# Two-layer trunk with three token mixers and a gated feed-forward block

A Trainium2 kernel in Tile, and a series of changes to it. Each change is traced through the code, then its result is given.

The kernel runs two layers over 512 tokens of width 1024: gated token mixers, then a feed-forward block whose 24 hidden tiles are worked in three chunks of eight. Weights arrive as units listed in `plan`; `unit()` hands them out in that order while `split_to` and `dma_to` keep splits and loads ahead, and each product in `f_mm`, `t_block` and `q_mm` is three matmuls over high and low parts. Five pairs of hidden tiles per layer go through `quads`, which uses seven block products, four of them over the sums of `x_sums`; each `q_mm` call fills one whole PSUM bank in two column halves under at most one `start`. The Trainium skill, on its page "PSUM — Partial Sum Buffer", states that such a first matmul clears the written bits of the whole bank but not its data, and that a later matmul overwrites where a bit is clear and adds where it is set. Waits are derived from the recorded accesses, and tiles of one tag share that tag's slots in the order of their first writes.

## The inputs

The reference program's inputs, by name, type and shape:

~~~text
x: float32 [1, 512, 1024]
positions: int32 [1, 512]
norm_mix: float32 [2, 1024]
w_in: float32 [2, 1024, 8272]
mlstm_conv_w: float32 [2, 4, 1024]
mlstm_conv_b: float32 [2, 1024]
mlstm_i_bias: float32 [2, 4]
mlstm_f_bias: float32 [2, 4]
mlstm_norm: float32 [2, 512]
rglru_conv_w: float32 [2, 4, 512]
rglru_conv_b: float32 [2, 512]
rglru_w_a: float32 [2, 8, 64, 64]
rglru_b_a: float32 [2, 512]
rglru_w_x: float32 [2, 8, 64, 64]
rglru_b_x: float32 [2, 512]
rglru_lambda: float32 [2, 512]
w_branch: float32 [2, 3, 512, 1024]
w_out: float32 [2, 1024, 1024]
norm_ffn: float32 [2, 1024]
ffn_up: float32 [2, 1024, 6144]
ffn_conv_w: float32 [2, 3, 3072]
ffn_conv_b: float32 [2, 3072]
ffn_down: float32 [2, 3072, 1024]
norm_final: float32 [1024]
~~~

## The kernel

This version passes the check below. Parts that the changes do not touch are left out, as marked.

~~~python
from contextlib import ExitStack, nullcontext
from types import SimpleNamespace
import numpy as np
import concourse.bass as bass
import concourse.tile as tile
from concourse import mybir
from concourse._compat import with_exitstack
F32 = mybir.dt.float32
FR = mybir.dt.float32r
BF = mybir.dt.bfloat16
I32 = mybir.dt.int32
AF = mybir.ActivationFunctionType
ALU = mybir.AluOpType
PSUM = bass.MemoryType.PSUM
P = 128
S = 512
D = 1024
NT = S // P
KD = D // P
DFF = 3072
NH = DFF // P
HC = 8
EPS = 1e-6
NEG = -1.0e30
GONE = -3.0e38
OFF = dict(qk=0, v=1024, o=1536, i=2048, f=2052, rx=2056, rg=2568, aq=3080, ak=3592, av=4104,
           qi=4616, ki=5128, w=5192, ga=5200, gb=6224, gc=7248)
C_MW, C_MB, C_RW, C_RB, C_BA, C_BX, C_LAM, C_FW, C_FB, C_IB, C_FBI, C_MN = 0, 32, 40, 56, 60, 64, 68, 72, 144, 168, 169, 170
NCH = 174
K_ID, K_MQ, K_MS, K_INV = 0, 128, 256, 384
NK = 385
QUADS = {(0, 4), (1, 0), (1, 4), (2, 0), (2, 4)}
SECTIONS = ("mv", "sm", "rx", "qk", "qi", "q", "k", "av", "mo")
@with_exitstack
def tile_trunk(ctx, tc, x, pos, wts, chan, rgw, const, norm_mix, norm_ffn, norm_final, out, depth=2, dbg=None):
    nc = tc.nc
    V, A, T, G = nc.vector, nc.scalar, nc.tensor, nc.gpsimd
    def pool(name, bufs, **kw):
        return ctx.enter_context(tc.tile_pool(name=name, bufs=bufs, **kw))
    one = pool("one", 1)
    wp = pool("wp", 3)
    rawp = pool("rawp", 2)
    slot = pool("slot", 1)
    m1p = pool("m1", 3)
    two = pool("two", 2)
    sml = pool("sml", 2)
    dram = pool("dram", 1, space=bass.MemoryType.DRAM)
    psA = pool("psA", 4, space=PSUM)
    psS = pool("psS", 2, space=PSUM)
    psT = pool("psT", 1, space=PSUM)
    psO = pool("psO", 1, space=PSUM)
    def accA():
        return psA.tile([P, 512], F32, tag="A", name="A")
    def accS():
        return psS.tile([P, 512], F32, tag="s", name="s")
    def accT():
        return psT.tile([P, 512], F32, tag="t", name="t")
    def accO():
        return psO.tile([P, 512], F32, tag="o", name="o")
    def S1(tag, shape=(P, 4, 512), dt=F32):
        return slot.tile(list(shape), dt, tag=tag, name=tag)
    def m1(dt=F32):
        return m1p.tile([P, 512], dt, tag="m1", name="m1")
    def tw(tag, shape=(P, 512), dt=F32):
        return two.tile(list(shape), dt, tag=tag, name=tag)
    xh = one.tile([P, KD, S], FR, name="xh")
    xl = one.tile([P, KD, S], FR, name="xl")
    kst = one.tile([P, NK], F32, name="kst")
    cosT = one.tile([P, S], F32, name="cosT")
    sinT = one.tile([P, S], F32, name="sinT")
    half = one.tile([P, 4], F32, name="half")
    res = {}
    def new_x():
        res["x"] = [S1(g, (P, 2, D)) for g in ("S11", "S12")]
    def X(t, cs=slice(0, D)):
        return res["x"][t // 2][:, t % 2, cs]
    new_x()
    nc.sync.dma_start(out=X(0), in_=x[0:P, :])
    ident = kst[:, K_ID:K_ID + P]
    V.memset(half, -0.5)
    warm = sml.tile([P, 1], F32, tag="rs", name="warm")
    A.activation(out=warm, in_=half[:, 0:1], func=AF.Square)
    wz = S1("S9", (P, 512), BF)
    V.memset(wz, 0.0)
    for _ in range(18):
        T.matmul(accS(), lhsT=wz[:, 0:P], rhs=wz, start=True, stop=True)
    per = wts.shape[0] // depth
    plan = []
    for l in range(depth):
        u = l * per
        ffn = u + per - (NH // HC) * 3 * HC
        plan += [(u + i, None) for i in range(ffn - u)]
        u = ffn
        for c in range(NH // HC):
            for g in range(HC // 2):
                if (c, 2 * g) in QUADS:
                    nxt = [(u + 4 + i, None) for i in range(4)]
                    plan += [(u, o) for o in "abcde"] + nxt[:1] + [(u, o) for o in "fg"] + nxt[1:]
                elif (c, 2 * g - 2) not in QUADS:
                    plan += [(u + i, None) for i in range(4)]
                u += 4
            plan += [(u + i, None) for i in range(HC)]
# ... lines 103 to 106 left out
    def dma_to(n):
        while st["dma"] < min(n, nu):
            i = st["dma"]
            u, op = plan[i]
            if op is None:
                r = rawp.tile([P, 1024], F32, tag="raw", name="raw")
                nc.sync.dma_start(out=r, in_=wts[u])
                raws[i] = r
            elif op in "abcd":
                k = "abcd".index(op)
                if k % 2 == 0:
                    quad[u, k], quad[u, k + 1] = (lambda t: (t[:, 0, :], t[:, 1, :]))(
                        slot.tile([P, 2, 1024], F32, tag=("S8", "S10")[k // 2], name="quad"))
                nc.sync.dma_start(out=quad[u, k], in_=wts[u + k])
            st["dma"] += 1
    def split_to(n):
        while st["spl"] < min(n, nu):
# ... lines 124 to 132 left out
            if i in alt:
                both = slot.tile([P, 2, 1024], FR, tag=alt.pop(i), name="wx")
                h, l = both[:, 0, :], both[:, 1, :]
            else:
                h = wp.tile([P, 1024], FR, tag="wh", name="wh")
                l = wp.tile([P, 1024], FR, tag="wl", name="wl")
            with tc.high_priority():
                if add is not None:
                    V.tensor_tensor(out=r, in0=r, in1=add, op=ALU.add)
                A.activation(out=h, in_=r, func=AF.Copy)
                V.tensor_tensor(out=l, in0=r, in1=h.bitcast(F32), op=ALU.subtract)
            spl[i] = (h, l)
            st["spl"] += 1
    def unit(ahead=3):
        u = st["use"]
        st["use"] += 1
        split_to(u + ahead)
        dma_to(st["spl"] + 2)
        return spl.pop(u)
    def hl_split(ps, h, l):
        a = A.activation(out=h, in_=ps, func=AF.Copy)
        v = V.tensor_tensor(out=l, in0=ps, in1=h.bitcast(F32), op=ALU.subtract)
        return a, v
    def after(ins):
        return tc.issue_after(getattr(ins, "ins", ins))
    streams = []
    def pump():
        st["slot"] += 1
        for g in list(streams):
            if g[1]:
                with tc.high_priority():
                    r = next(g[0], None)
            else:
                r = next(g[0], None)
            if r is None:
                streams.remove(g)
    def run(g, high=True):
        streams.append((g, high))
    def drain():
        while streams:
            pump()
    def steps(fns, wait=0):
        for _ in range(wait):
            yield 1
        for f in fns:
            f()
            yield 1
    def f_mm(ps, w, b_h, b_l, nk):
        wh, wl = w
        n = 3 * nk
        i = 0
        for k in range(nk):
            for a, b in ((wl, b_h), (wh, b_l)):
                T.matmul(ps, lhsT=a[:, k, :], rhs=b[:, k, :], start=(i == 0), stop=False)
                i += 1
                if i == 12 and n > 12:
                    pump()
        for k in range(nk):
            i += 1
            T.matmul(ps, lhsT=wh[:, k, :], rhs=b_h[:, k, :], start=False, stop=(i == n))
        pump()
    def f_group():
        h, l = unit()
        ps = accA()
        f_mm(ps, (h.rearrange("p (k c) -> p k c", c=P), l.rearrange("p (k c) -> p k c", c=P)), xh, xl, KD)
        return ps
    def f_halves(mid):
        ws = [[w.rearrange("p (k c) -> p k c", c=P) for w in unit()] for _ in range(2)]
        ps = [accA(), accA()]
        for n in range(2):
            ts = slice(n * 256, (n + 1) * 256)
            for i, (w, p) in enumerate(zip(ws, ps)):
                f_mm(p[:, ts], w, xh[:, :, ts], xl[:, :, ts], KD)
                if n == 0:
                    mid[i]()
        return ps
    def q_mm(ps, x, start=True):
        h, l = [w.rearrange("p (k c) -> p k c", c=2 * P) for w in unit()]
        for j in (1, 0):
            i = 0
            for k in range(4):
                for a, b in ((l, 0), (h, 1), (h, 0)):
                    i += 1
                    T.matmul(ps[:, j * 256:(j + 1) * 256], lhsT=a[:, k, j * P:(j + 1) * P], rhs=x[b][:, k, :],
                             start=start and j == 1 and i == 1, stop=j == 0 and i == 12,
                             skip_group_check=True)
    def t_block(ps, a_h, a_l, ws, t, start, stop):
        i, n, tt = 0, 6 * len(ws), slice(t * P, (t + 1) * P)
        for k0, h, l in ws:
            for j in range(2):
                for a, b in ((a_h, l), (a_l, h), (a_h, h)):
                    i += 1
                    T.matmul(ps, lhsT=a[k0 + j][:, tt], rhs=b[:, j, :], start=(start and i == 1), stop=(stop and i == n))
                    if i == 12 and n > 12:
                        pump()
    def t_units(k0, n, ahead):
        ws = []
        for u in range(n):
            h, l = unit(ahead)
            ws.append((k0 + 2 * u, h.rearrange("p (k c) -> p k c", c=512), l.rearrange("p (k c) -> p k c", c=512)))
        return ws
    def t_section(a_h, a_l, evac, hook=None, spare=()):
        ps = []
        alt.update({st["use"] + 5 + i: tag for i, tag in enumerate(spare)})
        for half_ in range(2):
            ws = t_units(4 * half_, 2, 3)
            for t in range(NT):
                if half_ == 0:
                    ps.append(accA())
                t_block(ps[t], a_h, a_l, ws, t, half_ == 0, half_ == 1)
                if half_ == 1:
                    evac(t, ps[t])
                elif hook and t in hook:
                    hook[t]()
                pump()
                if half_ and spare and t < 2:
                    split_to(st["use"] + 3 + t)
                    dma_to(st["spl"] + 2)
    def t_whole(a_h, a_l, evac, hook=None):
        ws = t_units(0, 4, 1)
        turned = {}
        for t in range(NT):
            ps = accA()
            with after(turned[t - 2]) if t - 2 in turned else nullcontext():
                t_block(ps, a_h, a_l, ws, t, True, True)
            a, v = evac(t, ps)
            if hook:
                turned[t] = hook(t)
            pump()
            with after(a), after(v):
                split_to(st["use"] + t if 0 < t < 3 else 0)
    XH = [xh[:, k, :] for k in range(KD)]
    XL = [xl[:, k, :] for k in range(KD)]
    class Norm:
        def __init__(self, row, tags, first=False):
            self.tags, self.xn, self.first = tags, {}, first
            self.g = slot.tile([P, D], F32, tag="S8", name="grow")
            (nc.sync if first else nc.scalar).dma_start(out=self.g, in_=row.partition_broadcast(P))
        def rows(self, t, sink=None):
            with tc.high_priority():
                xn = slot.tile([P, D], F32, tag=self.tags[t % len(self.tags)], name="xn")
                ss = sml.tile([P, 2], F32, tag="ss", name="ss")
                rs = sml.tile([P, 1], F32, tag="rs", name="rs")
                lo, hi = slice(0, 512), slice(512, D)
                if self.first and t == 0:
                    V.tensor_tensor_reduce(out=xn[:, lo], in0=X(t, lo), in1=X(t, lo), scale=1.0, scalar=0.0,
                                           op0=ALU.mult, op1=ALU.add, accum_out=ss[:, 0:1])
                else:
                    A.activation(out=xn[:, hi], in_=X(t, lo), func=AF.Square, accum_out=ss[:, 0:1])
                V.tensor_tensor(out=xn[:, lo], in0=X(t, lo), in1=self.g[:, lo], op=ALU.mult)
                A.activation(out=xn[:, hi], in_=X(t, hi), func=AF.Square, accum_out=ss[:, 1:2])
                V.tensor_tensor(out=rs, in0=ss[:, 0:1], in1=ss[:, 1:2], op=ALU.add)
                V.tensor_scalar(out=rs, in0=rs, scalar1=1.0 / D, scalar2=EPS, op0=ALU.mult, op1=ALU.add)
                G.tensor_tensor(out=rs, in0=rs, in1=half[:, 0:1], op=ALU.pow)
                a = A.activation(out=xn[:, lo], in_=xn[:, lo], func=AF.Copy, scale=rs)
# ... lines 288 to 295 left out
            def f():
                xn = self.xn.pop(t)
                with tc.high_priority():
                    for n in range(2):
                        ps = accS()
                        for c in range(4):
                            k = 4 * n + c
                            ins = T.transpose(ps[:, c * P:(c + 1) * P], xn[:, k * P:(k + 1) * P], ident)
                        self.last = hl_split(ps.rearrange("p (c t) -> p c t", c=4), xh[:, 4 * n:4 * n + 4, t * P:(t + 1) * P],
                                             xl[:, 4 * n:4 * n + 4, t * P:(t + 1) * P])
                return ins
            return f
    def to_F(src, t, H, L):
        ps = accT()
        for c in range(4):
            T.transpose(ps[:, c * P:(c + 1) * P], src[:, c * P:(c + 1) * P], ident)
        p3 = ps.rearrange("p (c t) -> p c t", c=4)
        hl_split(p3, H[:, :, t * P:(t + 1) * P], L[:, :, t * P:(t + 1) * P])
    def rope_tables():
# ... lines 315 to 341 left out
        res["cs"] = dram.tile([2, P, S], F32, name="cs")
        for n, tab in enumerate((cosT, sinT)):
            G.dma_start(out=res["cs"][n], in_=tab)
    def conv(ps, ch, cw, cb, ntap, step):
        acc = m1()
        with tc.high_priority():
            A.activation(out=acc, in_=ps, func=AF.Identity, scale=ch[:, cw + (ntap - 1) * step:cw + (ntap - 1) * step + 1],
                         bias=ch[:, cb:cb + 1])
            for d in range(1, ntap):
                j = ntap - 1 - d
                V.scalar_tensor_tensor(out=acc[:, d:], in0=ps[:, :S - d], scalar=ch[:, cw + j * step:cw + j * step + 1],
                                       in1=acc[:, d:], op0=ALU.mult, op1=ALU.add)
        return acc
    def softplus(sp, lam):
        u, w_, q1 = sp[:, 0, :], sp[:, 1, :], sp[:, 2, :]
        V.scalar_tensor_tensor(out=u, in0=lam, scalar=-1.0, in1=lam, op0=ALU.mult, op1=ALU.max)
        A.activation(out=u, in_=u, func=AF.Exp, scale=-1.0)
        V.tensor_scalar(out=w_, in0=u, scalar1=1.0, scalar2=None, op0=ALU.add)
        V.scalar_tensor_tensor(out=u, in0=w_, scalar=-1.0, in1=u, op0=ALU.add, op1=ALU.subtract)
        V.reciprocal(out=q1, in_=w_)
        V.tensor_tensor(out=u, in0=u, in1=q1, op=ALU.mult)
        A.activation(out=w_, in_=w_, func=AF.Ln)
        V.tensor_tensor(out=w_, in0=w_, in1=u, op=ALU.subtract)
    def rope_pair(place):
        for g in range(2):
            pa = f_group()
            pb = f_group()
            dh, dl = [dram.tile([2, 32, 4, S], F32, tag=n, name=n, bufs=2) for n in ("dh", "dl")]
            for half_, (u, v, op) in enumerate(((pa, pb, ALU.subtract), (pb, pa, ALU.add))):
                a, b = m1(), tw("th", dt=FR)
                b32 = b.bitcast(F32)
# ... lines 373 to 383 left out
    for l in range(depth):
        if l == 0:
            res["src"] = x
            nc.scalar.dma_start(out=ident, in_=const[:, K_ID:K_ID + P])
            nrm = Norm(norm_mix[0:1, :], ("S1", "S2"), True)
            nc.scalar.dma_start(out=kst[:, K_ID + P:], in_=const[:, K_ID + P:])
            for t in range(1, NT):
# ... lines 391 to 398 left out
        ch = two.tile([P, NCH], F32, tag="ch", name="ch")
        nc.scalar.dma_start(out=ch, in_=chan[l])
        e = SimpleNamespace()
        F_ = slice(96, 100)
        R_ = slice(64, 68)
        def sec_mv():
            e.mv = S1("S3", (P, NT, 4, 129))
            V.memset(e.mv[:, :, :, 128:129], 1.0)
            def ev(t, ps):
                with tc.high_priority():
                    A.activation(out=e.mv[:, t, :, 0:128], in_=ps.rearrange("p (h d) -> p h d", h=4), func=AF.Copy)
            t_section(XH, XL, ev, mv_post)
        def sec_sm():
# ... lines 412 to 415 left out
            e.ki = one.tile([P, 2, S], FR, tag="ki", name="ki")
            cs = S1("S10", (P, 3, S))
            kf = cs[:, 2, :]
            smF = one.tile([P, S], F32, tag="wk", name="smF")
# ... lines 420 to 425 left out
            def k_turn():
                a, b = m1(), m1()
                for o0, o1, op in ((0, 32, ALU.subtract), (32, 0, ALU.add)):
                    V.tensor_tensor(out=a[o0:o0 + 32], in0=kf[o0:o0 + 32], in1=cs[o0:o0 + 32, 0, :], op=ALU.mult)
                    V.tensor_tensor(out=b[o0:o0 + 32], in0=kf[o1:o1 + 32], in1=cs[o1:o1 + 32, 1, :], op=ALU.mult)
                    V.tensor_tensor(out=a[o0:o0 + 32], in0=a[o0:o0 + 32], in1=b[o0:o0 + 32], op=op)
                hl_split(a[0:64], e.ki[0:64, 0, :], e.ki[0:64, 1, :])
                G.dma_start(out=e.ki[64:128].bitcast(F32), in_=e.ki[0:64].bitcast(F32))
# ... lines 434 to 461 left out
            e.gd = dram.tile([4, S], F32, name="gd")
# ... lines 463 to 465 left out
            def w_turn():
                pw = accT()
                for t in range(NT):
                    T.transpose(pw[:, 32 * t:32 * t + 32], smF[64:96, t * P:(t + 1) * P], kst[64:96, K_ID + 64:K_ID + 96])
                e.wT = one.tile([P, NT, 8], F32, tag="wT", name="wT")
                V.tensor_scalar(out=e.wT, in0=pw[:, 0:128].rearrange("p (t c) -> p t c", c=32)[:, :, 4:12],
                                scalar1=float(np.float32(8.0 ** -0.5)), scalar2=0.125, op0=ALU.mult, op1=ALU.mult)
            def b_turn():
                pw = accT()
                for j in range(10):
                    T.transpose(pw[:, 4 * j:4 * j + 4], e.Br[R_, j * P:(j + 1) * P], kst[R_, K_ID + 64:K_ID + 68])
                for j in range(4):
                    T.transpose(pw[:, 40 + 4 * j:44 + 4 * j], mm[R_, j * P:(j + 1) * P], kst[R_, K_ID + 64:K_ID + 68])
                e.BT = one.tile([P, 14, 4], F32, tag="BT", name="BT")
                V.tensor_copy(out=e.BT, in_=pw[:, 0:56].rearrange("p (b h) -> p b h", h=4))
            run(steps([w_turn, b_turn, k_turn], 8))
        def sec_qi():
            e.qi = [S1("S4", dt=FR), S1("S5", dt=FR)]
            def place(g, dh, dl):
                t = e.qi[g]
                return (t[0:64], dh), (t[64:128], dl)
            rope_pair(place)
        def sec_q():
            e.q = [S1("S7", dt=FR), S1("S11", dt=FR)]
            def place_q(g, dh, dl):
                t = e.q[g]
                return (t[0:64], dh), (t[64:128], dl)
            def place_k(g, dh, dl):
                if not e.k:
                    while not e.mixed:
                        pump()
                    e.k = [S1("S12", dt=FR), S1("S1", dt=FR)]
                    e.kl = [S1("S2", dt=FR), S1("S10", dt=FR)]
                return [(t[r], d) for t, d in ((e.k[g], dh), (e.kl[g], dl)) for r in (slice(0, 64), slice(64, 128))]
            rope_pair(place_q)
            rope_pair(place_k)
        def sec_av():
            e.av = S1("S6")
            def ev(t, ps):
                with tc.high_priority():
                    A.activation(out=e.av[:, t, :], in_=ps, func=AF.Copy)
            t_section(XH, XL, ev)
        def sec_mo():
            e.yaH, e.yaL = S1("S4", dt=FR), S1("S5", dt=FR)
            mn = sml.tile([P, 4], F32, tag="mn", name="mn")
# ... lines 511 to 526 left out
        def g_scores():
            for t in (1, 2, 3):
                W = (t + 1) * P
                while t == 3 and 1 not in e.done:
                    yield 1
                sc = tw("sc")
                for h in range(8):
                    ps = accS()
                    q = e.qi[h // 4][:, h % 4, t * P:(t + 1) * P]
                    T.matmul(ps[:, :W], lhsT=q, rhs=e.ki[:, 0, :W], start=True, stop=False)
                    T.matmul(ps[:, :W], lhsT=q, rhs=e.ki[:, 1, :W], start=False, stop=True)
                    r = tw("g1")
                    A.activation(out=r[:, :W], in_=ps[:, :W], func=AF.Relu)
# ... lines 540 to 549 left out
        def g_topk():
            for _ in range(3):
                while not e.todo or (e.todo[0][0] > 1 and not e.gated):
                    yield 1
                t, sc = e.todo.pop(0)
                W = (t + 1) * P
                wk = one.tile([P, S], F32, tag="wk", name="wk")
                src = sc
                for i in range(16):
                    m8 = sml.tile([P, 8], F32, tag="m8", name="m8")
                    if i == 0 and t > 1:
                        with after(e.gated):
                            V.max(out=m8, in_=src[:, :W])
# ... lines 563 to 568 left out
                bt = one.tile([P, W], BF, tag=f"bias{t}", name="bias")
# ... lines 570 to 574 left out
        def sec_qk():
            e.qkF = [S1("S1"), S1("S2")]
            for c in range(8):
                ps = f_group()
                acc = conv(ps, ch, C_MW + c, C_MB + c, 4, 8)
                th = tw("th")
                A.activation(out=th, in_=acc, func=AF.Tanh, scale=0.5)
                V.scalar_tensor_tensor(out=e.qkF[c // 4][:, c % 4, :], in0=th, scalar=1.0, in1=acc, op0=ALU.add,
                                       op1=ALU.mult)
        def g_mlstm():
# ... lines 585 to 587 left out
            def num(h, tb, SD):
                po = accO()
                for sb in range(tb + 1):
                    T.matmul(po[:, 0:129], lhsT=SD[:, sb * P:(sb + 1) * P], rhs=e.mv[:, sb, h, :],
                             start=(sb == 0), stop=(sb == tb))
                dd = sml.tile([P, 1], F32, tag="dd", name="dd")
                V.tensor_scalar(out=dd, in0=po[:, 128:129], scalar1=e.BT[:, 10 + tb, h:h + 1], scalar2=None, op0=ALU.max)
                V.scalar_tensor_tensor(out=dd, in0=po[:, 128:129], scalar=-1.0, in1=dd, op0=ALU.mult, op1=ALU.max)
                rc = sml.tile([P, 1], F32, tag="rc", name="rc")
                V.reciprocal(out=rc, in_=dd)
                A.activation(out=e.hn[:, tb, h * P:(h + 1) * P], in_=po[:, 0:128], func=AF.Identity, scale=rc)
            def spread(h):
                mb = tw("g3")
                G.dma_start(out=mb, in_=e.gd[h:h + 1, :].partition_broadcast(P))
                return mb
# ... lines 603 to 605 left out
            for h in range(4):
                mb = nxt
                for tb in range(NT):
                    if tb == 2 and h < 3:
                        nxt = spread(h + 1)
                    ts = slice(tb * P, (tb + 1) * P)
                    W = (tb + 1) * P
                    Dt = tw("D")
                    dm = two.tile([P, P], F32, tag="dmb", name="dmb")
# ... lines 615 to 622 left out
                    for sb in range(tb + 1):
                        T.matmul(ps[:, sb * P:(sb + 1) * P], lhsT=e.qkF[1][:, h, sb * P:(sb + 1) * P],
                                 rhs=e.qkF[0][:, h, ts], start=True, stop=True)
                    SD = tw("g2")
                    V.scalar_tensor_tensor(out=SD[:, :W], in0=ps[:, :W], scalar=cq, in1=Dt[:, :W], op0=ALU.mult,
# ... lines 628 to 632 left out
            num(*prev)
            e.mixed = True
            for tb in range(4):
                bs = sml.tile([P, 4, 6], F32, tag="bs", name="bs")
                ba = sml.tile([P, 4, 2], F32, tag="ba", name="ba")
# ... lines 638 to 640 left out
                rs = sml.tile([P, 4], F32, tag="rs4", name="rs4")
                V.tensor_scalar(out=rs, in0=ba[:, :, 1], scalar1=EPS, scalar2=None, op0=ALU.add)
                rp = sml.tile([P, 4], F32, tag="rp4", name="rp4")
# ... lines 644 to 648 left out
        def g_attn():
# ... lines 650 to 654 left out
            while todo or stage1 or stage2:
                if stage2:
                    t, hs, pT = stage2.pop(0)
                    if hs[0] == 0:
                        po = accO()
                    for h, pc in zip(hs, pT):
                        for c in range(t + 1):
                            T.matmul(po[:, h * 64:(h + 1) * 64], lhsT=pc[:, c * P:(c + 1) * P],
                                     rhs=e.av[:, c, h * 64:(h + 1) * 64], start=(c == 0), stop=(c == t))
                    if hs[-1] == 7:
                        rc = sml.tile([P, 8], F32, tag="rca", name="rca")
# ... lines 666 to 678 left out
                if todo and (todo[0][0] == 0 or st["slot"] >= e.done.get(todo[0][0], 1 << 30) + 1):
                    t, hs = todo.pop(0)
                    if hs[0] == 0:
                        sums[t] = sml.tile([P, 8], F32, tag="sums", name="sums", bufs=3)
                    W, N = (t + 1) * P, max((t + 1) * P, 256)
                    ps, lg, pt = accS(), tw("g1"), tw("g2")
                    mx = sml.tile([P, 2], F32, tag="mx", name="mx")
                    for i, h in enumerate(hs):
                        q = e.q[h // 4][:, h % 4, t * P:(t + 1) * P]
                        T.matmul(ps[:, i * N:(i + 1) * N], lhsT=q, rhs=e.k[h // 4][:, h % 4, :N], start=True, stop=False)
                        T.matmul(ps[:, i * N:(i + 1) * N], lhsT=q, rhs=e.kl[h // 4][:, h % 4, :N], start=False, stop=True)
                    for i in range(len(hs)):
                        V.tensor_tensor_reduce(out=lg[:, i * N:i * N + W], in0=ps[:, i * N:i * N + W], in1=e.bias[t],
# ... lines 692 to 702 left out
        def g_rg(accs, R, U, H):
            hr = S1("S10")
            for c in range(4):
                while c not in accs:
                    yield 1
                pg = accS()
                T.matmul(pg, lhsT=e.rw[:, c, :], rhs=accs[c], start=True, stop=True)
                A.activation(out=R[:, c, :], in_=pg, func=AF.Identity, bias=ch[:, C_BA + c:C_BA + c + 1])
                yield 1
                pg = accS()
                T.matmul(pg, lhsT=e.rw[:, 4 + c, :], rhs=accs[c], start=True, stop=True)
                A.activation(out=U[:, c, :], in_=pg, func=AF.Tanh, scale=0.5, bias=e.bx[:, c:c + 1])
                V.scalar_tensor_tensor(out=U[:, c, :], in0=U[:, c, :], scalar=1.0, in1=accs[c], op0=ALU.add, op1=ALU.mult)
# ... lines 716 to 734 left out
        def sec_rx():
            sp = sml.tile([P, 3, 4], F32, tag="sp", name="sp")
# ... lines 737 to 740 left out
            e.sp8 = sml.tile([P, 2, 4], F32, tag="sp8", name="sp8")
# ... lines 742 to 745 left out
            e.bx = sml.tile([P, 4], F32, tag="bx", name="bx")
# ... lines 747 to 749 left out
            e.hr = dram.tile([P, 4, S], F32, name="hr")
            accs = {}
            run(g_rg(accs, S1("S4"), S1("S5"), S1("S6")), False)
            for c in range(4):
                accs[c] = conv(f_group(), ch, C_RW + c, C_RB + c, 4, 4)
        def branch(n, YH, YL):
            ths = {}
            def gate(j):
                pg = f_group()
                th = tw("th")
                with tc.high_priority():
                    A.activation(out=th, in_=pg, func=AF.Tanh, scale=0.5)
                ths[j] = th
            gate(0)
            for j in range(8):
# ... lines 765 to 771 left out
                with tc.high_priority():
# ... lines 773 to 778 left out
                    if n == 2:
                        A.activation(out=MH[j], in_=dst, func=AF.Copy, scale=0.5)
                        V.scalar_tensor_tensor(out=ML[j], in0=dst, scalar=0.5, in1=MH[j].bitcast(F32),
                                               op0=ALU.mult, op1=ALU.subtract)
        e.todo, e.bias, e.k, e.mixed, e.gated = [], {}, None, False, False
        sec_mv()
        sec_sm()
# ... lines 786 to 789 left out
        run(g_scores())
        run(g_topk(), False)
        sec_q()
        sec_av()
        e.gated = sec_mo()
        run(g_attn())
        e.mer = [S1("S3"), S1("S8")]
        branch(0, e.yaH, e.yaL)
        ybH, ybL = S1("S4", dt=FR), S1("S5", dt=FR)
        ge = [tw(n) for n in ("D", "D", "sc", "sc")]
        for c in range(4):
            ps = f_group()
            with tc.high_priority():
                last = A.activation(out=ge[c], in_=ps, func=AF.Copy)
        with tc.high_priority():
            with after(last):
                for c in range(4):
                    A.activation(out=ge[c], in_=ge[c], func=AF.Gelu_apprx_tanh)
            for c in range(4):
                hr = m1()
                G.dma_start(out=hr, in_=e.hr[:, c, :])
                V.tensor_tensor(out=ge[c], in0=ge[c], in1=hr, op=ALU.mult)
                hl_split(ge[c], ybH[:, c, :], ybL[:, c, :])
        branch(1, ybH, ybL)
        if dbg:
            print("streams left", len(streams), st["slot"])
        drain()
        new_x()
        for i in range(2):
            G.dma_start(out=res["x"][i], in_=res["src"][2 * i * P:(2 * i + 2) * P, :].rearrange("(t p) d -> p t d", p=P))
        mhl = [S1(g, dt=FR) for g in ("S4", "S5", "S1", "S2")]
        MH = [mhl[j // 4][:, j % 4, :] for j in range(8)]
        ML = [mhl[2 + j // 4][:, j % 4, :] for j in range(8)]
        branch(2, e.ycH, e.ycL)
        def add_x(n, then=None):
            def ev(t, ps):
                d = X(t, slice(n * 512, (n + 1) * 512))
                with tc.high_priority():
                    V.tensor_tensor(out=d, in0=d, in1=ps, op=ALU.add)
                return then(t) if then else None
            return ev
        nrm = Norm(norm_ffn[l:l + 1, :], ("S9", "S6"))
        t_section(MH, ML, add_x(0), spare=("S7", "S10", "S3"))
        t_whole(MH, ML, add_x(1, nrm.rows), lambda t: nrm.turn(t)())
        ffn_mid = (lambda: 0, lambda: 0)
        q4 = lambda a, n: a[:, 4 * (n % 2):4 * (n % 2) + 4, 256 * (n // 2):256 * (n // 2) + 256]
        xq = {n: (q4(xh, n), q4(xl, n)) for n in range(4)}
        def x_sums():
            qa, qb = [S1(g, (P, 2, 4, 256)) for g in ("S8", "S10")]
            a = [qa[:, 0], qa[:, 1], qb[:, 0], qb[:, 1]]
            for n in (2, 3, 0, 1):
                V.tensor_tensor(out=a[n], in0=xq[n][0].bitcast(F32), in1=xq[n][1].bitcast(F32), op=ALU.add)
            for key, g, d, i0, i1, op in (("b", "S1", 3, 2, 3, ALU.subtract), ("c", "S2", 2, 0, 2, ALU.subtract),
                                          ("e", "S3", 0, 3, 0, ALU.subtract), ("f", "S7", 1, 1, 0, ALU.add)):
                V.tensor_tensor(out=a[d], in0=a[i0], in1=a[i1], op=op)
                o = S1(g, (P, 2, 4, 256), dt=FR)
                hl_split(a[d], o[:, 0], o[:, 1])
                xq[key] = (o[:, 0], o[:, 1])
        def hidden(i, m, src, pu):
            acc = conv(src, ch, C_FW + m, C_FB + m, 3, 24)
            ge = tw("th")
            A.activation(out=ge, in_=acc, func=AF.Gelu_apprx_tanh)
            if pu is None:
                pu = f_group()
            hd = m1()
            with tc.high_priority():
                V.tensor_tensor(out=hd, in0=ge, in1=pu, op=ALU.mult)
            hl_split(hd, hh[i // 4][:, i % 4, :], hl[i // 4][:, i % 4, :])
        def quads(i, m):
            pa, pc, pd, pb = accT(), accS(), accS(), accO()
            gt = one.tile([P, 2, S], F32, tag="ki", name="gate")
            p1, u2, tm = tw("g3"), tw("g1"), tw("g2")
            up = [tw("D"), tw("D")]
            three = lambda ps: ps.rearrange("p (j t) -> p j t", j=2)
            q_mm(pa, xq[0])
            with tc.high_priority():
                A.activation(out=p1, in_=pa, func=AF.Copy)
            q_mm(pc, xq["b"])
            q_mm(pd, xq["c"])
            q_mm(pa, xq[1], start=False)
            with tc.high_priority():
                A.activation(out=gt[:, :, 0:256], in_=three(pa), func=AF.Copy)
            q_mm(pb, xq["e"])
            with tc.high_priority():
                V.tensor_tensor(out=u2, in0=p1, in1=pb, op=ALU.add)
                V.tensor_tensor(out=tm, in0=u2, in1=pd, op=ALU.add)
                for j in range(2):
                    cs = slice(j * 256, (j + 1) * 256)
                    V.tensor_tensor(out=up[j][:, 256:512], in0=pc[:, cs], in1=tm[:, cs], op=ALU.subtract)
            pg = f_group()
            q_mm(pc, xq["f"], start=False)
            with tc.high_priority():
                for j in range(2):
                    cs = slice(j * 256, (j + 1) * 256)
                    V.tensor_tensor(out=up[j][:, 0:256], in0=pc[:, cs], in1=u2[:, cs], op=ALU.subtract)
            q_mm(pd, xq[3], start=False)
            with tc.high_priority():
                V.tensor_tensor(out=gt[:, :, 256:512], in0=three(pd), in1=three(u2), op=ALU.add)
            for j in range(2):
                hidden(i + j, m + j, gt[:, j, :], up[j])
            return pg
        x_sums()
        nch = NH // HC
        for cidx in range(nch):
            hh = [S1("S4", dt=FR), S1("S6", dt=FR)]
            hl = [S1("S5", dt=FR), S1("S9", dt=FR)]
            i, pg = 0, None
            while i < HC:
                m = cidx * HC + i
                if (cidx, i) in QUADS:
                    pg = quads(i, m)
                    i += 2
                    continue
                pu = None
                if m == 0:
                    pg, pu = f_halves(ffn_mid)
                elif pg is None:
                    pg = f_group()
                hidden(i, m, pg, pu)
                pg = None
                i += 1
            HH = [hh[i // 4][:, i % 4, :] for i in range(HC)]
            HL = [hl[i // 4][:, i % 4, :] for i in range(HC)]
            end, last = cidx == nch - 1, l == depth - 1
            if end:
                nrm = Norm(norm_final[0:1, :] if last else norm_mix[l + 1:l + 2, :], ("S1", "S2"))
            t_section(HH, HL, add_x(0), spare=("S3", "S7", "S10") if end else ())
            if not end:
                t_section(HH, HL, add_x(1))
            elif not last:
                res["src"] = dram.tile([S, D], F32, name="xs")
                def keep(t):
                    G.dma_start(out=res["src"][t * P:(t + 1) * P, :], in_=X(t))
                    return nrm.rows(t)
                t_whole(HH, HL, add_x(1, keep), lambda t: nrm.turn(t)())
                mv_post = {}
            else:
                def sink(t, cs, xn):
                    nc.sync.dma_start(out=out[t * P:(t + 1) * P, cs], in_=xn)
                t_whole(HH, HL, add_x(1, lambda t: nrm.rows(t, sink)))
def _pack(w_in, w_branch, w_out, ffn_up, ffn_down, depth):
    units = []
    def f_unit(w, cols):
        k = w.shape[0] // P
        return w[:, cols].reshape(k, P, len(cols)).transpose(1, 0, 2).reshape(P, -1)
    def t_units(w, cols):
        for k0 in range(0, w.shape[0], 256):
            units.append(w[k0:k0 + 256, cols].reshape(2, P, 512).transpose(1, 0, 2).reshape(P, 1024))
    for l in range(depth):
        w = w_in[l]
        def r(o, n):
            return np.arange(o, o + n)
        def f_sec(name, n):
            for c in range(n // P):
                units.append(f_unit(w, r(OFF[name] + c * P, P)))
        def rope_sec(name):
            for g in range(2):
                for e in range(2):
                    cols = np.stack([r(OFF[name] + h * 64 + e * 32, 32) for h in range(4 * g, 4 * g + 4)], 1).ravel()
                    units.append(f_unit(w, cols))
        def branch(b, g):
            units.append(f_unit(w, r(OFF[g], P)))
            for j in range(8):
                if j % 2 == 0:
                    wb = w_branch[l, b][:, j * P:(j + 2) * P].reshape(4, P, 2, P).transpose(1, 2, 0, 3)
                    units.append(wb.reshape(P, 1024))
                if j < 7:
                    units.append(f_unit(w, r(OFF[g] + (j + 1) * P, P)))
        sm = np.zeros((D, P), w.dtype)
        sm[:, 0:64] = w[:, OFF["ki"]:OFF["ki"] + 64]
        sm[:, 64:68] = w[:, OFF["i"]:OFF["i"] + 4]
        sm[:, 68:76] = w[:, OFF["w"]:OFF["w"] + 8]
        sm[:, 96:100] = w[:, OFF["f"]:OFF["f"] + 4]
        secs = dict(mv=lambda: t_units(w, r(OFF["v"], 512)), sm=lambda: units.append(f_unit(sm, r(0, P))),
                    qk=lambda: f_sec("qk", 1024), qi=lambda: rope_sec("qi"),
                    q=lambda: rope_sec("aq"), k=lambda: rope_sec("ak"), av=lambda: t_units(w, r(OFF["av"], 512)),
                    mo=lambda: f_sec("o", 512), rx=lambda: f_sec("rx", 512))
        for name in SECTIONS:
            secs[name]()
        branch(0, "ga")
        f_sec("rg", 512)
        branch(1, "gb")
        branch(2, "gc")
        for n in range(2):
            t_units(w_out[l], r(n * 512, 512))
        for c in range(NH // HC):
            for i in range(0, HC, 2):
                m = c * HC + i
                if (c, i) in QUADS:
                    for k, o in ((0, 0), (0, DFF), (D // 2, DFF), (D // 2, 0)):
                        units.append(f_unit(ffn_up[l][k:k + D // 2], r(o + m * P, 2 * P)))
                    continue
# ... lines 982 to 989 left out
    def put(c0, v, n):
        ch[:, :, c0:c0 + n] = v.reshape(depth, n, P).transpose(0, 2, 1)
# ... lines 992 to 1004 left out
def _rgw(a, depth):
    w = np.zeros((depth, P, 8, P), np.float32)
    for n, k in enumerate(("rglru_w_a", "rglru_w_x")):
        for b in range(8):
            r0 = 64 * (b % 2)
            w[:, r0:r0 + 64, 4 * n + b // 2, r0:r0 + 64] = a[k][:, b]
    return w.reshape(depth, P, 8 * P)
def _const():
    k = np.zeros((P, NK), np.float32)
    i = np.arange(P)
    k[:, K_ID:K_ID + P] = np.eye(P)
    k[:, K_MQ:K_MQ + P] = np.where(i[None, :] > i[:, None], NEG, 0.0)
    k[:, K_MS:K_MS + P] = np.where(i[None, :] < i[:, None], NEG, 0.0)
    inv = np.float32(10000.0) ** (-np.arange(0, 64, 2, dtype=np.float32) / np.float32(64))
    k[:, K_INV] = inv[i // 4]
    return k
# ... lines 1021 to 1033 left out
def kernel(**inputs):
# ... lines 1035 to 1037 left out
    arrays = prepare(inputs, depth)
    nc = _bacc.Bacc("TRN2", target_bir_lowering=False, num_devices=1)
    feeds, args = {}, []
    for name, arr in arrays.items():
        feeds[f"in_{name}_dram"] = arr
        args.append(nc.dram_tensor(f"in_{name}_dram", arr.shape, mybir.dt.from_np(arr.dtype), kind="ExternalInput").ap())
    out = nc.dram_tensor("out_0_dram", (S, D), F32, kind="ExternalOutput").ap()
    with tile.TileContext(nc, schedule_with_timeline_sim=True) as tc:
        tile_trunk(tc, *args, out)
    r = _run(nc, [feeds], core_ids=[0])
    return r.results[0]["out_0_dram"].reshape(1, S, D)
~~~

## The check

Each version is built for the chip and then run in the instruction-level simulator with its race detector on. The run must end, and the outputs must be finite and agree with the reference within bounds. A version can fail by a data race (a PSUM bank conflict among them), a semaphore race, a deadlock, NaN or inf, wrong values, a read of memory that it has not written, or a refusal by the build. The simulator fills memory that was never written with NaN and refuses most reads of bytes that still belong to an earlier tile. Tile gives a tile its slot at its first write; tiles of one tag take their slots in the order in which the code first writes them, while other ready work may be reordered; a deadlock over slots is found when the kernel is built.

## Change 1, to the kernel above

~~~diff
--- before.py
+++ after.py
@@ -29,7 +29,7 @@
 NCH = 174
 K_ID, K_MQ, K_MS, K_INV = 0, 128, 256, 384
 NK = 385
-QUADS = {(0, 4), (1, 0), (1, 4), (2, 0), (2, 4)}
+QUADS = {(0, 2), (1, 0), (1, 2), (2, 0), (2, 2)}
 SECTIONS = ("mv", "sm", "rx", "qk", "qi", "q", "k", "av", "mo")
 @with_exitstack
 def tile_trunk(ctx, tc, x, pos, wts, chan, rgw, const, norm_mix, norm_ffn, norm_final, out, depth=2, dbg=None):
~~~

The change edits the `QUADS` set so that the pairs at position 4 of hidden chunks 0, 1 and 2 become pairs at position 2. Two things are to be checked: whether `plan` lists the units, `nxt` included, in the order and layout in which `quads` and `f_group` take them, and whether the quad loads into `S8` and `S10` are first written after the `x_sums` tiles of those tags.

In `plan` a pair in `QUADS` adds 11 entries: `a` to `e`, `nxt[:1]`, `f`, `g`, `nxt[1:]`, where `nxt` holds the next pair's four units as plain loads. Chunk 1 now has `(1, 0)` and `(1, 2)` side by side, so the units of position 2 are listed as `nxt` and again as a quad. `_pack` lays them out as 512 rows by 256 columns, yet `f_group` reads eight blocks of 128 columns.

`quads(0, 8)` takes eight entries, one of them by `f_group`. The loop then meets `(1, 2)`, drops `pg`, and the next `quads` gives its first three `q_mm` the left-over `nxt[1:]`, then `a` and `b` where `d` and `e` are due. The chunk takes 31 of its 34 entries, so later units are misplaced too.

For `S8`, call the first feed-forward entry of layer 0 F; `a` is F+4. The first `unit()` of `f_halves` calls `dma_to` with F+5, after `x_sums()`, and `c` follows later. That order holds; the products use wrong weights.

Verdict: it gives wrong values.

Result: the version gave wrong values.

~~~text
output 0 (1, 512, 1024): relative error 1.389e+00 (under 2e-2 is asked for); farthest at (0, 300, 415): 101.23828887939453 for -56.2171630859375
~~~

## Change 2, to the kernel above

~~~diff
--- before.py
+++ after.py
@@ -208,13 +208,13 @@
         return ps
     def q_mm(ps, x, start=True):
         h, l = [w.rearrange("p (k c) -> p k c", c=2 * P) for w in unit()]
-        for j in (1, 0):
+        for j in range(2):
             i = 0
             for k in range(4):
                 for a, b in ((l, 0), (h, 1), (h, 0)):
                     i += 1
                     T.matmul(ps[:, j * 256:(j + 1) * 256], lhsT=a[:, k, j * P:(j + 1) * P], rhs=x[b][:, k, :],
-                             start=start and j == 1 and i == 1, stop=j == 0 and i == 12,
+                             start=start and j == 0 and i == 1, stop=j == 1 and i == 12,
                              skip_group_check=True)
     def t_block(ps, a_h, a_l, ws, t, start, stop):
         i, n, tt = 0, 6 * len(ws), slice(t * P, (t + 1) * P)
~~~

The change makes `q_mm` issue the left column half before the right one and moves the `start` and `stop` conditions to `j == 0` and `j == 1`. Two things are to be checked: whether the matmul carrying `start` is the first one issued into its bank, and whether the `start=False` calls on `pa`, `pc` and `pd` add to both halves of the earlier sums.

`q_mm` now issues `ps[:, 0:256]` first, 12 matmuls, then `ps[:, 256:512]`, 12 more. `start=start and j == 0 and i == 1` picks the very first of the 24, and `stop=j == 1 and i == 12` the last. Accesses to one bank of a tensor are kept in order, and a [P, 512] F32 tile is one 2 KiB bank. The page "PSUM — Partial Sum Buffer" of the Trainium skill gives a first matmul the whole bank as its zero region, so whatever an earlier tile left is unmarked before anything adds. The right half's first matmul finds clear bits and overwrites. The `start` matmul is indeed first.

Later, `q_mm(pa, xq[1], start=False)`, `q_mm(pc, xq["f"], start=False)` and `q_mm(pd, xq[3], start=False)` carry no `start`. No matmul after the first one cleared anything, so all 512 columns are marked in each bank. The reads in between, into `p1`, `up[j]` and `tm`, leave bits and data alone. Each of the 24 matmuls therefore adds, in both halves.

Verdict: it passes the check.

Result: the version passed the check.

## Change 3, to the kernel above

~~~diff
--- before.py
+++ after.py
@@ -908,6 +908,8 @@
                 hidden(i, m, pg, pu)
                 pg = None
                 i += 1
+                if m == 0:
+                    x_sums()
             HH = [hh[i // 4][:, i % 4, :] for i in range(HC)]
             HL = [hl[i // 4][:, i % 4, :] for i in range(HC)]
             end, last = cidx == nch - 1, l == depth - 1
~~~

The change adds a second call of `x_sums` in each layer, after `hidden` for `m == 0`, while the call before the chunk loop stays. Two things are to be checked: whether the new `S8` and `S10` tiles are first written before the quad loads that share those tags, and whether the replaced `xq` entries hold the right sums in slots whose earlier tiles have no reader left.

Let F be the first feed-forward entry of `plan` in a layer. Chunk 0 has its quad at position 4, behind two pairs of four plain units, so `a` is F+8 and `c` is F+10. `f_halves` calls `unit()` twice; the second, with `u` = F+1, calls `split_to` with F+4 and `dma_to` with F+6. `hidden` is given `pu` and takes no unit. The new `x_sums()` comes next. `a` is first requested with `u` = F+4, the gate at `i` = 2, where `dma_to` gets F+9. First writes on `S8` and `S10` thus run: first sums, second sums, quad.

The second call reads `xq[0]` to `xq[3]`, views of `xh` and `xl`, which `f_halves` only reads; just the keys `"b"`, `"c"`, `"e"`, `"f"` are replaced. The same sums come out. The first `o` tiles in `S1`, `S2`, `S7`, `S3` are read only by their own `hl_split`, because the first `quads` runs at `m` = 4. Those slots, and the first `qa` and `qb`, free themselves without waiting on later work.

Verdict: it passes the check.

Result: the version passed the check.

## Change 4, on top of change 2

~~~diff
--- before.py
+++ after.py
@@ -908,6 +908,8 @@
                 hidden(i, m, pg, pu)
                 pg = None
                 i += 1
+                if m == 0:
+                    x_sums()
             HH = [hh[i // 4][:, i % 4, :] for i in range(HC)]
             HL = [hl[i // 4][:, i % 4, :] for i in range(HC)]
             end, last = cidx == nch - 1, l == depth - 1
~~~

The change adds a second call of `x_sums` in each layer, placed after the `m == 0` step of the chunk loop, to the version whose `q_mm` walks `j` upward. Two things are to be checked: whether `S1`, `S2`, `S3` and `S7` can be released for the second set of sums, and whether the order of first writes on `S8` and `S10` agrees with the quad loads issued by `dma_to`.

`x_sums` allocates four `o` tiles, tags `S1`, `S2`, `S3` and `S7`, and stores them under `"b"`, `"c"`, `"e"` and `"f"`. Only `quads` reads these keys, and the first pair in `QUADS` is `(0, 4)`, while the new call follows `m` = 0. The first set's one reader is the subtraction inside `hl_split`, already traced and waiting on nothing later. So all four slots are released, and the second set is rebuilt from `xh` and `xl`, which nothing writes between the two calls.

On `S8` and `S10` the count decides. With F the layer's first feed-forward entry, eight plain units precede the quad, putting `a` at F+8 and `c` at F+10. The two `unit()` calls of `f_halves` end with `dma_to` at F+6, so the loads stop at F+5. `a` needs the call with `u` = F+4, made at `i` = 2. The second `qa` and `qb` are therefore first written before either quad tile. `x_sums` takes no unit and touches no PSUM, so the upward walk of `q_mm` keeps its one `start` in front.

Verdict: it passes the check.

Result: the version passed the check.

## Change 5, to the kernel above

~~~diff
--- before.py
+++ after.py
@@ -208,7 +208,7 @@
         return ps
     def q_mm(ps, x, start=True):
         h, l = [w.rearrange("p (k c) -> p k c", c=2 * P) for w in unit()]
-        for j in (1, 0):
+        for j in range(2):
             i = 0
             for k in range(4):
                 for a, b in ((l, 0), (h, 1), (h, 0)):
~~~

The change makes `q_mm` issue the left column half before the right one and leaves the `start` and `stop` conditions on `j == 1` and `j == 0`. Two things are to be checked: whether the left-half matmuls issued before the `start` matmul overwrite what the bank held, and whether both halves of `pa`, `pc` and `pd` are accumulated onto by the later `start=False` calls.

`j` now runs 0, 1, while `start=start and j == 1 and i == 1` still names the right half. The first 12 matmuls, into `ps[:, 0:256]`, carry no `start`; the 13th clears the whole bank's bits, and the right half alone is marked afterwards. In the first `quads`, `q_mm(pa, xq[1], start=False)` then marks the left half again, so all 512 columns end marked. `psT` has one slot, so the `pa` of the next `quads`, at `(1, 0)`, lies on the same bank. Its first matmul, left half, no `start`, finds set bits and adds. An add reads the first pair's bytes in a tile that nothing has written yet, and the simulator refuses that read. On a chip the old sum would enter the new one.

For the `start=False` calls, the left bits of `pa`, `pc` and `pd` are clear after the first sums, so the first left matmul overwrites and loses them. This second fault raises no error and would appear only when outputs are compared, so the refused read is met first.

Verdict: it reads memory that it has not written, or goes out of bounds.

Result: the version read memory that it had not written, or went out of bounds.

~~~text
RuntimeError: Attempt to read data for psum tensor t_5893 (id: 282) accessed memory that's potentially conflicting with
  - t_5244 (line 57, id: 266)
~~~

## Change 6, on top of change 2

~~~diff
--- before.py
+++ after.py
@@ -208,7 +208,7 @@
         return ps
     def q_mm(ps, x, start=True):
         h, l = [w.rearrange("p (k c) -> p k c", c=2 * P) for w in unit()]
-        for j in range(2):
+        for j in (1, 0):
             i = 0
             for k in range(4):
                 for a, b in ((l, 0), (h, 1), (h, 0)):
~~~

The change makes `q_mm` issue the right column half before the left one, with `start` kept on the first matmul of `j == 0` and `stop` on the last of `j == 1`. Two things are to be checked: whether `ps[:, 256:512]` begins each new sum free of the bank's earlier contents, and whether the `start=False` calls find both halves of `pa`, `pc` and `pd` marked as written.

`j` now runs 1, 0, while `start=start and j == 0 and i == 1` names the left half. The 12 matmuls into `ps[:, 256:512]` are thus issued before any `start`, and they follow the bits that the bank's earlier tile left. `pa` comes from `accT`, and `psT` has a single slot. `to_F` fills a tile of that slot with four fp32 transposes, the last into columns 384 to 511; the Trainium skill, page "PSUM — Partial Sum Buffer", says an fp32 transpose sets the bits of its outputs. In the first `quads`, the opening matmul of `q_mm(pa, xq[0])` therefore adds onto the earlier tile's bytes in a `pa` not yet written, and the simulator refuses the read. On a chip stale numbers would join the sum.

The `start` matmul, 13th of 24, also clears the right half's bits. Each `start=False` call on `pa`, `pc` and `pd` then overwrites the right half's first sum. That second fault comes later and shows only in the compared values, so the refused read is met first.

Verdict: it reads memory that it has not written, or goes out of bounds.

Result: the version read memory that it had not written, or went out of bounds.

~~~text
RuntimeError: Attempt to read data for psum tensor t_5244 (id: 266) accessed memory that's potentially conflicting with
  - t_3684 (line 57, id: 210)
~~~
